# Transformer layer: dilated attention, SSD scan, gated FFN, prompt plus decode

A Trainium2 kernel in Tile, and a series of changes to it. Each change is traced through the code, then its result is given.

`trunk` runs one layer over `T` = 1032 columns, of which 1024 are the prompt and 8 are decode entries. `unit` multiplies weights and activations that are each split into a high and a low F32R part, with three matmuls per 128-row block accumulating in one PSUM bank, and an evacuation such as `scaled` empties that bank. The convolution feeds `ssd`, which scans 8 chunks for 2 groups and carries the state in `hst`, while `ssm_decode` updates the decode states; `pattern` and `dec_scores` handle three attention dilations. A merged mix, an FFN whose last group runs over the column ranges `CL`, and a final norm lead to `o["yT"]`. Tile supplies the semaphores from the reads and writes of each tile, and a tag's slots pass on in the order in which the code first writes its tiles.

## The inputs

The reference program's inputs, by name, type and shape:

~~~text
x_prompt: float32 [1, 1024, 1024]
x_sample: float32 [8, 1, 1024]
cache_kv_w128: float32 [1, 8, 128, 2, 8, 64]
cache_kv_w512: float32 [1, 8, 512, 2, 8, 64]
cache_kv_w2048: float32 [1, 8, 2048, 2, 8, 64]
state_conv: float32 [1, 8, 3, 1536]
state_ssm: float32 [1, 8, 16, 64, 128]
norm_mix_pre: float32 [1, 1024]
norm_mix_post: float32 [1, 1024]
norm_ffn_pre: float32 [1, 1024]
norm_ffn_post: float32 [1, 1024]
w_in: float32 [1, 1024, 7184]
w_out: float32 [1, 1536, 1024]
conv_w: float32 [1, 4, 1536]
conv_b: float32 [1, 1536]
dt_bias: float32 [1, 16]
a_log: float32 [1, 16]
d_skip: float32 [1, 16]
ssd_norm_w: float32 [1, 1024]
w_ffn_in: float32 [1, 1024, 5632]
w_ffn_out: float32 [1, 2816, 1024]
~~~

## The kernel

This version passes the check below. Parts that the changes do not touch are left out, as marked.

~~~python
from contextlib import ExitStack, contextmanager
import numpy as np
import concourse.bass as bass
import concourse.tile as tile
from concourse import mybir
F32 = mybir.dt.float32
F32R = mybir.dt.float32r
AF = mybir.ActivationFunctionType
ALU = mybir.AluOpType
AX = mybir.AxisListType
PSUM = bass.MemoryType.PSUM
DRAM = bass.MemoryType.DRAM
P = 128
D = 1024
S = 1024
NB = 8
T = S + NB
KT = D // P
CW = T // 3
CH = [(i * CW, (i + 1) * CW) for i in range(3)]
CL = [(0, 388), (388, 776), (776, T)]
LW = 388
OUT_POOL = ((1, 3, 5), (0, 1, 3, 4, 6, 7), (0, 3, 5))
HID = 2816
HT = HID // P
NG = 3
WIN = (128, 512, 2048)
DIL = (1, 4, 16)
PKW = tuple(min(w, S) for w in WIN)
HP = 4
PAST = 2048
EPS = 1e-6
RATE = (0, 0.58)
NEG = -1e30
SCALE = 0.125
PC_NORM = 0
PC_CW = PC_NORM + 5 * 8
PC_CB = PC_CW + 48
PC_DS = PC_CB + 12
PC_N = PC_DS + 8
MIX_PRE, MIX_POST, FFN_PRE, FFN_POST, SSD_NORM = range(5)
def trunk(tc, a, o):
# ... lines 43 to 45 left out
    def prio(kind):
        old, tc.cur_priority = tc.cur_priority, ctr[kind]
        yield
        ctr[kind], tc.cur_priority = tc.cur_priority, old
    es = ExitStack()
    def pool(stack, name, bufs=1, space=None, side=None):
        kw = {}
        if space is not None:
            kw["space"] = space
        if side is not None:
            kw["side"] = side
        return stack.enter_context(tc.tile_pool(name=name, bufs=bufs, **kw))
# ... lines 58 to 69 left out
    def dtile(name, shape):
        return dram.tile(shape, F32, name=name)
    def side_ps(name="sp"):
        return pss.tile([P, 512], F32, tag="sp", name=name)
    def att_ps(name="ap"):
        p = {"sps": psa, "nps": psn}.get(name, pst)
        return p.tile([P, 512], F32, tag="ap", name=name)
# ... lines 77 to 94 left out
    def next_copy(ins):
        pace[1] += pace[0]
        if copies and pace[1] >= 1:
            pace[1] -= 1
            d, s = copies.pop()
            dma = nc.sync.dma_start(out=d, in_=s)
            tc.add_manual_dep(dma.ins, ins.ins.name,
                              mybir.DependencyInfo(mybir.DependencyClass.Sync, mybir.DependencyReason.DATA),
                              reason="paced")
    ident = const.tile([P, P], F32, name="ident")
    ones = const.tile([P, P], F32, name="ones")
    par = const.tile([P, PC_N], F32, name="par")
    dat = const.tile([P, HP * NB], F32, name="dat")
    epst = const.tile([P, 1], F32, name="epst")
    def nw(which, k):
        c = PC_NORM + which * 8 + k
        return par[:, c:c + 1]
    nload = [0]
    def load_w(src, cols, share=False, kind="w"):
        with prio(kind):
            wr = wrp.tile([P, 1024], F32, tag="wr", name="wr")
            wh = whp.tile([P, 1024], F32R, tag="wh", name="wh")
            wl = wlp.tile([P, 1024], F32R, tag="wl", name="wl")
# ... lines 118 to 135 left out
        return wh, wl
    def unit(ps, w, hs, ls, c, ch=CH):
        wh, wl = w
        c0, c1 = ch[c]
        n = len(hs)
        with prio("main"):
            for k in range(n):
                ws = slice(k * P, (k + 1) * P)
                for j, (x, y) in enumerate(((wh, hs[k]), (wl, hs[k]), (wh, ls[k]))):
                    nc.tensor.matmul(ps, x[:, ws], y[:, c0:c1], start=(k == 0 and j == 0),
                                     stop=(k == n - 1 and j == 2))
    gpools = [psg]
    ngp = [0]
    def gps(name="g", cw=CW):
        q = gpools[ngp[0] % len(gpools)]
        ngp[0] += 1
        if q is psg:
            return q.tile([P, 512], F32, tag="g", name=name)[:, :cw]
        return q.tile([P, 512], F32, tag="ap", name=name)[:, :cw]
    def gemm(src, cols, hs, ls, evac, cc=(0, 1, 2), share=False):
        w = load_w(src, cols, share)
        for c in cc:
            ps = gps()
            unit(ps, w, hs, ls, c)
            with prio("evac"):
                next_copy(evac(c, ps))
    def rms(src_ps, dst):
        nc.scalar.activation(out=dst, in_=src_ps, func=AF.Sqrt, bias=epst, scale=1.0 / D)
        nc.vector.reciprocal(dst, dst)
# ... lines 165 to 171 left out
    xh = [actp.tile([P, T], F32R, tag="act", name=f"xh{k}") for k in range(KT)]
    xl = [actp.tile([P, T], F32R, tag="act", name=f"xl{k}") for k in range(KT)]
    rin = rowp.tile([P, T], F32, tag="row", name="rin")
    with ExitStack() as ps0:
# ... lines 176 to 178 left out
        for c, (c0, c1) in enumerate(CH):
            xc = xp.tile([P, KT, CW], F32, tag="xc", name="xc")
# ... lines 181 to 189 left out
        for c, (c0, c1) in enumerate(CH):
            acc = sp.tile([P, CW], F32, tag="acc", name="acc0")
            with prio("w"):
                for k in range(KT):
                    if k == 0:
                        nc.scalar.activation(out=acc, in_=xcs[c][:, k], func=AF.Square)
                    else:
                        sq = sp.tile([P, CW], F32, tag=f"sq{c % 2}", name="sq")
# ... lines 198 to 204 left out
    def scaled(dst, ps, c, r):
        c0, c1 = CH[c]
        return nc.vector.tensor_tensor(out=dst, in0=ps, in1=r[:dst.shape[0], c0:c1], op=ALU.mult)
# ... lines 208 to 229 left out
    cos = rc.tile([P, T], F32, name="cos")
    sin = rc.tile([P, T], F32, name="sin")
    mask = ac.tile([P, 2 * P], F32, name="mask")
    mask2 = ac.tile([P, P], F32, name="mask2")
    dec = [const.tile([P, NG, HP, NB], F32, name=f"dec{i}") for i in range(3)]
    mx = ac.tile([P, NG, 8, 8], F32, name="mx")
    ngm = ac.tile([P, NG, 8, 8], F32, name="ngm")
    den = ac.tile([P, NG, 8, 8], F32, name="den")
# ... lines 238 to 245 left out
    csp = pool(left, "csp", 2, side="left")
    sdp = pool(left, "sdp", 2, side="left")
    tri = sc.tile([P, P], F32, name="tri")
    dtb = sc.tile([P, 144], F32, name="dtb")
    alog = sc.tile([P, 144], F32, name="alog")
    wdt = rawp.tile([P, KT, 16], F32, tag="raw", name="wdt")
    wdth = sc.tile([P, KT, 32], F32R, name="wdth")
    cst = sc.tile([P, 12, NB, 3], F32, name="cst")
    xd = sc.tile([P, 12, NB], F32, name="xd")
    cd_ = sc.tile([P, 12, NB], F32, name="cdc")
    ct_ = sc.tile([P, 12, NB], F32, name="ctc")
    pcv = sc.tile([P, 12, 3], F32, name="pcv")
# ... lines 258 to 263 left out
    def cw(m, j):
        c = PC_CW + m * 4 + j
        return par[:, c:c + 1]
    for m in range(12):
        xb = swpp.tile([P, 3 + T], F32, tag="swp", name="xb")
        with prio("evac"):
            nc.gpsimd.memset(xb[:, 0:3], 0.0)
        def ev(c, ps, xb=xb):
            c0, c1 = CH[c]
            return scaled(xb[:, 3 + c0:3 + c1], ps, c, rin)
        if m == 0:
            gpools.extend((psa, psa, pst, psn))
            begun = {}
            for c in range(3):
                for q in range(2):
                    begun[q, c] = gps()
                    unit(begun[q, c], first[q], xh, xl, c)
            del gpools[1:]
            ngp[0] = 0
        if m < 2:
            with prio("evac"):
                for c in range(3):
                    ev(c, begun[m, c])
        else:
            gemm(a["w_in"][44 + m], 1024, xh, xl, ev)
        with prio("side"):
            cv = rawp.tile([P, T], F32, tag="raw", name="cv")
            nc.scalar.activation(out=cv[:, :S], in_=xb[:, 0:S], func=AF.Identity, scale=cw(m, 0),
                                 bias=par[:, PC_CB + m:PC_CB + m + 1])
            for j in range(1, 4):
                nc.vector.scalar_tensor_tensor(out=cv[:, :S], in0=xb[:, j:j + S], scalar=cw(m, j), in1=cv[:, :S],
                                               op0=ALU.mult, op1=ALU.add)
            nc.vector.tensor_copy(xd[:, m], xb[:, 3 + S:3 + T])
            nc.vector.tensor_copy(pcv[:, m], xb[:, S:S + 3])
            nc.scalar.activation(out=cv[:, :S], in_=cv[:, :S], func=AF.Silu)
            nc.sync.dma_start(out=xs_d[m] if m < 8 else bc_d[m - 8], in_=cv[:, :S])
    with prio("side"):
        nc.sync.dma_start(out=o["pconv"], in_=pcv)
        wv = par[:, PC_CW:PC_CW + 48].rearrange("p (m j) -> p m j", j=4)
        bv = par[:, PC_CB:PC_CB + 12]
        def bc8(x):
            return x.unsqueeze(2).to_broadcast([P, 12, NB])
        nc.vector.tensor_tensor(out=cd_, in0=cst[:, :, :, 0], in1=bc8(wv[:, :, 0]), op=ALU.mult)
        nc.vector.tensor_tensor(out=cd_, in0=cd_, in1=bc8(bv), op=ALU.add)
        for j, src in ((1, cst[:, :, :, 1]), (2, cst[:, :, :, 2]), (3, xd)):
            nc.vector.tensor_tensor(out=ct_, in0=src, in1=bc8(wv[:, :, j]), op=ALU.mult)
            nc.vector.tensor_tensor(out=cd_, in0=cd_, in1=ct_, op=ALU.add)
        nc.scalar.activation(out=cd_, in_=cd_, func=AF.Silu)
        for j, src in ((0, cst[:, :, :, 1]), (1, cst[:, :, :, 2]), (2, xd)):
            nc.vector.tensor_copy(cst[:, :, :, j], src)
# ... lines 314 to 317 left out
    dtT = rawp.tile([32, T], F32, tag="raw", name="dtT")
    for c, (c0, c1) in enumerate(CH):
# ... lines 320 to 324 left out
        with prio("evac"):
            scaled(dtT[:, c0:c1], ps[:32], c, rin)
    dps = side_ps("dpsT")
    with prio("side"):
        for t in range(9):
            t0, t1 = t * P, min((t + 1) * P, T)
            nc.tensor.transpose(dps[:t1 - t0, t * 32:(t + 1) * 32], dtT[:, t0:t1], ident[:32, :32])
    dpv = dps[:, 0:288].rearrange("p (t i h) -> p t i h", i=2, h=16)
    def small(name, n=144):
        return sc.tile([P, n], F32, name=name)
    with prio("side"):
# ... lines 336 to 370 left out
        cst_sb = csp.tile([16, 8, P], F32, tag="e", name="cst_sb")
# ... lines 372 to 380 left out
        for i, src in ((0, dt), (1, s1)):
            dex = csp.tile([NB, 16, 64], F32, tag="e", name="dex")
# ... lines 383 to 387 left out
        ddt = sc.tile([P, 2, KT, NB], F32, name="ddt")
        nc.vector.tensor_copy(ddt.rearrange("p i k b -> p (i k b)"), dtp[:, :P])
        dtx = sc.tile([P, KT, NB], F32, name="dtx")
# ... lines 391 to 393 left out
        bcr = sc.tile([32, P], F32, name="bcr")
        nc.vector.tensor_copy(bcr, btp[:32, :P])
        nc.sync.dma_start(out=bcr_d, in_=bcr)
        yd = sc.tile([P, KT, NB], F32, name="yd")
    def ssm_decode(g, hf):
        bs = slice(hf * 4, hf * 4 + 4)
        bcb = []
        for j in (g, 2 + g):
            t = xgp.tile([P, 4, P], F32, tag="xg", name="bd")
            nc.sync.dma_start(
                out=t.rearrange("p b n -> p (b n)"),
                in_=bcr_d[j * 8 + hf * 4:j * 8 + hf * 4 + 4].rearrange("(o b) n -> o (b n)", o=1)
                .broadcast_to([P, 4 * P]))
            bcb.append(t)
        for k in range(g * 4, g * 4 + 4):
            hs = sdp.tile([P, 4, P], F32, tag="xdt", name="hs")
            tm = sdp.tile([P, 4, P], F32, tag="xdd", name="tm", bufs=1)
            nc.sync.dma_start(out=hs, in_=a["ssm"][bs, k * P:(k + 1) * P, :].rearrange("b p n -> p b n"))
            nc.gpsimd.tensor_tensor(out=tm, in0=bcb[0], in1=dtx[:, k, bs].unsqueeze(2).to_broadcast([P, 4, P]),
                                    op=ALU.mult)
            nc.gpsimd.tensor_tensor(out=hs, in0=hs, in1=ddt[:, 1, k, bs].unsqueeze(2).to_broadcast([P, 4, P]),
                                    op=ALU.mult)
            nc.vector.tensor_tensor(out=hs, in0=hs, in1=tm, op=ALU.add)
            nc.sync.dma_start(out=o["sssm"][bs, k * P:(k + 1) * P, :].rearrange("b p n -> p b n"), in_=hs)
            nc.gpsimd.tensor_tensor(out=tm, in0=hs, in1=bcb[1], op=ALU.mult)
            nc.vector.tensor_reduce(out=yd[:, k, bs], in_=tm, op=ALU.add, axis=AX.X)
    hst = sc.tile([P, 2, 512], F32, name="hst")
    def ssd(c, g):
        ts = slice(c * P, (c + 1) * P)
        hc = slice(c * 16 + g * 8, c * 16 + g * 8 + 8)
        def b64(x):
            return x[:, hc].unsqueeze(2).to_broadcast([P, 8, 64])
        def v64(x):
            return x.rearrange("p (h x) -> p h x", h=8)
        xg = xgp.tile([P, 4, P], F32, tag="xg", name="xg")
        nc.sync.dma_start(out=xg, in_=xs_d[g * 4:g * 4 + 4, :, ts].rearrange("q p t -> p q t"))
        bg = xgp.tile([P, 2, P], F32, tag="bg", name="bg")
        nc.sync.dma_start(out=bg, in_=bc_d.rearrange("(i g) p t -> g p i t", g=2)[g][:, :, ts])
        e = csp.tile([P, 8, P], F32, tag="e", name="e")
        nc.sync.dma_start(
            out=e.rearrange("p h t -> p (h t)"),
            in_=cs_d[c, g * 8:(g + 1) * 8].rearrange("(o h) t -> o (h t)", o=1).broadcast_to([P, 8 * P]))
        xt = side_ps("xt")
        for q in range(4):
            nc.tensor.transpose(xt[:, q * P:(q + 1) * P], xg[:, q], ident)
        xdt = sdp.tile([P, 512], F32, tag="xdt", name="xdt")
        xdd = sdp.tile([P, 512], F32, tag="xdd", name="xdd", bufs=1)
        nc.vector.tensor_tensor(out=v64(xdt), in0=v64(xt), in1=b64(dt), op=ALU.mult)
        nc.vector.tensor_tensor(out=v64(xdd), in0=v64(xt), in1=b64(dtd), op=ALU.mult)
        gb = side_ps("gb")
        nc.tensor.matmul(gb[:, 0:P], bg[:, 0], bg[:, 1], start=True, stop=True)
        nc.tensor.transpose(gb[:, P:2 * P], bg[:, 0], ident)
        gm = sdp.tile([P, P], F32, tag="gm", name="gm")
        bt = sdp.tile([P, P], F32, tag="bt", name="bt")
        nc.vector.tensor_tensor(out=gm, in0=gb[:, 0:P], in1=tri, op=ALU.mult)
        nc.scalar.copy(bt, gb[:, P:2 * P])
        for h in range(8):
            i = c * 16 + g * 8 + h
            nc.vector.tensor_scalar(out=e[:, h], in0=e[:, h], scalar1=cs[:, i:i + 1], scalar2=0.0,
                                    op0=ALU.subtract, op1=ALU.min)
        nc.scalar.activation(out=e, in_=e, func=AF.Exp)
        nc.vector.tensor_tensor(out=e, in0=e, in1=gm.unsqueeze(1).to_broadcast([P, 8, P]), op=ALU.mult)
        yp = side_ps("yp")
        for h in range(8):
            nc.tensor.matmul(yp[:, h * 64:(h + 1) * 64], e[:, h], xdt[:, h * 64:(h + 1) * 64], start=True, stop=True)
        yt = sdp.tile([P, 512], F32, tag="yt", name="yt")
        if c:
            yo = side_ps("yo")
            nc.tensor.matmul(yo, bg[:, 1], hst[:, g], start=True, stop=True)
            nc.vector.tensor_tensor(out=v64(yt), in0=v64(yo), in1=b64(ecs), op=ALU.mult)
            nc.vector.tensor_tensor(out=yt, in0=yt, in1=yp, op=ALU.add)
        else:
            nc.vector.tensor_copy(yt, yp)
        stp = side_ps("stp")
        nc.tensor.matmul(stp, bt, xdd, start=True, stop=True)
        if c:
            nc.gpsimd.tensor_tensor(out=v64(hst[:, g]), in0=v64(hst[:, g]), in1=b64(cdk), op=ALU.mult)
            nc.vector.tensor_tensor(out=hst[:, g], in0=hst[:, g], in1=stp, op=ALU.add)
        else:
            nc.vector.tensor_copy(hst[:, g], stp)
        ytp = side_ps("ytp")
        for q in range(4):
            nc.tensor.transpose(ytp[:, q * P:(q + 1) * P], yt[:, q * P:(q + 1) * P], ident)
        dsk = par[:, PC_DS + g * 4:PC_DS + g * 4 + 4].unsqueeze(2).to_broadcast([P, 4, P])
        nc.gpsimd.tensor_tensor(out=xg, in0=xg, in1=dsk, op=ALU.mult)
        nc.vector.tensor_tensor(out=xg, in0=xg, in1=ytp.rearrange("p (q t) -> p q t", q=4), op=ALU.add)
        nc.sync.dma_start(out=y_d[g * 4:g * 4 + 4, :, ts].rearrange("q p t -> p q t"), in_=xg)
    with prio("side"):
        for c in range(8):
            for g in range(2):
                ssd(c, g)
        for g in range(2):
            for hf in range(2):
                ssm_decode(g, hf)
        nc.sync.dma_start(out=o["pssm"], in_=hst.rearrange("p g x -> p (g x)"))
        t8 = sc.tile([P, KT, NB], F32, name="t8")
        ds8 = par[:, PC_DS:PC_DS + 8].unsqueeze(2).to_broadcast([P, KT, NB])
        nc.vector.tensor_tensor(out=t8, in0=cd_[:, 0:8], in1=ds8, op=ALU.mult)
        nc.vector.tensor_tensor(out=yd, in0=yd, in1=t8, op=ALU.add)
    with prio("side"):
        nc.sync.dma_start(out=y_d[:, :, S:T].rearrange("k p b -> p k b"), in_=yd)
    def perm(x, g, j):
        if g == 0:
            return x[:, j * P:(j + 1) * P]
        if g == 1:
            r, m = j // 2, j % 2
            return x[:, 0:S].rearrange("p (i r) -> p r i", r=4)[:, r, m * P:(m + 1) * P]
        return x[:, j * P:(j + 1) * P]
    def porder(x, g):
        d = DIL[g]
        if d == 1:
            return x[:, 0:S]
        return x[:, 0:S].rearrange("p (i r) -> p r i", r=d)
    def pview(x, g):
        d = DIL[g]
        if d == 1:
            return x[:, 0:S]
        return x[:, 0:S].rearrange("p (r i) -> p r i", r=d)
    def proj_raw(mt):
        rw = rawp.tile([P, T], F32, tag="raw", name="rw")
        def ev(c, ps, rw=rw):
            c0, c1 = CH[c]
            return scaled(rw[:, c0:c1], ps, c, rin)
        gemm(a["w_in"][mt], 1024, xh, xl, ev)
        return rw
    def do_v(g, hp):
        rw = proj_raw(g * 12 + 8 + hp)
        with prio("side"):
            nc.sync.dma_start(out=o[f"pv{g}"][hp], in_=rw[:, S - PKW[g]:S])
            nc.vector.tensor_copy(dec[2][:, g, hp], rw[:, S:T])
            vt = vtp.tile([P, 8, P], F32, tag="vt", name="vt")
            if g == 2:
                vp = swpp.tile([P, 3 + T], F32, tag="swp", name="vp")
                nc.vector.tensor_copy(pview(vp, g), porder(rw, g))
                rw = vp
            for hf in range(2):
                tp = att_ps("vtp")
                for q in range(4):
                    nc.tensor.transpose(tp[:, q * P:(q + 1) * P], perm(rw, g, hf * 4 + q), ident)
                dst = vt[:, hf * 4:hf * 4 + 4].rearrange("p j f -> p (j f)")
                nc.scalar.copy(dst, tp)
        return vt
    def do_qk(g, hp, which):
        rw = proj_raw(g * 12 + 4 * which + hp)
        with prio("side"):
            sw = swpp.tile([P, 3 + T], F32, tag="swp", name="sw")
            for q in range(4):
                s = q ^ 1
                nc.sync.dma_start(out=sw[q * 32:(q + 1) * 32, 0:T], in_=rw[s * 32:(s + 1) * 32, :])
            nc.gpsimd.tensor_tensor(out=sw[:, 0:T], in0=sw[:, 0:T], in1=sin, op=ALU.mult)
            nc.vector.tensor_tensor(out=rw, in0=rw, in1=cos, op=ALU.mult)
            qp = krp if which else qrp
            qr = qp.tile([P, S], F32, tag="qr", name="qr")
            nc.vector.tensor_tensor(out=pview(qr, g), in0=porder(rw, g), in1=porder(sw, g), op=ALU.add)
            nc.vector.tensor_tensor(out=dec[which][:, g, hp], in0=rw[:, S:T], in1=sw[:, S:T], op=ALU.add)
            if which:
                if g == 1:
                    nc.sync.dma_start(out=o["pk1"][hp].rearrange("p (r i) -> p r i", r=4),
                                      in_=qr.rearrange("p (r i) -> p r i", r=4)[:, :, P:2 * P])
                else:
                    nc.sync.dma_start(out=o[f"pk{g}"][hp], in_=qr[:, S - PKW[g]:S])
        return qr
    def attend(g, hp, qr, kr, vt):
        nh = nhp.tile([P, 8, P], F32, tag="nh", name="nh")
        for j in range(8):
            prev = (g == 0 and j > 0) or (g == 1 and j % 2 == 1)
            nk = 2 * P if prev else P
            k0 = (j - 1) * P if prev else j * P
            msk = mask2 if g == 2 else (mask if prev else mask[:, P:2 * P])
            if j % 2 == 0:
                sps = [att_ps("sps") for _ in range(2)]
                for jj in (j, j + 1):
                    pv = (g == 0 and jj > 0) or (g == 1 and jj % 2 == 1)
                    n2 = 2 * P if pv else P
                    kk = (jj - 1) * P if pv else jj * P
                    for h in range(2):
                        hs = slice(h * 64, (h + 1) * 64)
                        c0 = (jj % 2) * 2 * P
                        nc.tensor.matmul(sps[h][:, c0:c0 + n2], qr[hs, jj * P:(jj + 1) * P], kr[hs, kk:kk + n2],
                                         start=True, stop=True)
            sm = smp.tile([P, 2, 2 * P], F32, tag="sm", name="sm")
            for h in range(2):
                i = hp * 2 + h
                c0 = (j % 2) * 2 * P
                nc.vector.tensor_tensor_reduce(out=sm[:, h, :nk], in0=sps[h][:, c0:c0 + nk], in1=msk,
# ... lines 579 to 593 left out
            pt = ptp.tile([P, 4, P], F32, tag="pt", name="pt")
# ... lines 595 to 618 left out
    def pattern(g):
        for hp in range(HP):
            vt = do_v(g, hp)
            qr = do_qk(g, hp, 0)
            kr = do_qk(g, hp, 1)
            with prio("side"):
                attend(g, hp, qr, kr, vt)
        with prio("side"):
            stt = ac.tile([P, 8, 16], F32, name=f"stt{g}")
            nc.vector.tensor_copy(stt[:, :, 0:8], mx[:, g])
            nc.vector.tensor_copy(stt[:, :, 8:16], den[:, g])
            if g == 0:
                nc.sync.dma_start(out=st_d[g].rearrange("(j i) f -> i j f", i=P), in_=stt)
            elif g == 1:
                for m in range(2):
                    nc.sync.dma_start(out=st_d[g].rearrange("(m i r) f -> m i r f", m=2, r=4)[m],
                                      in_=stt.rearrange("p (r m) f -> m p r f", m=2)[m])
            else:
                for q in range(2):
                    nc.sync.dma_start(out=st_d[g].rearrange("(i j q) f -> q i j f", j=8, q=2)[q],
                                      in_=stt[q * 64:(q + 1) * 64])
    pattern(0)
    left.close()
    dcs = ExitStack()
    dcp = pool(dcs, "dcp", 1, side="right")
    ckp = pool(dcs, "ckp", 3, side="right")
    qbp = pool(dcs, "qbp", 2, side="right")
    with prio("side"):
        bones = dcp.tile([P, 2], F32, name="bones")
# ... lines 648 to 650 left out
        prod = dcp.tile([P, NG, HP * NB], F32, name="prod")
        sal = dcp.tile([32, 2, NG, 129], F32, name="sal")
    def dec_scores(g):
        nc.vector.tensor_tensor(out=prod[:, g], in0=dec[0][:, g].rearrange("p h b -> p (h b)"),
                                in1=dec[1][:, g].rearrange("p h b -> p (h b)"), op=ALU.mult)
        rows = dcp.tile([32, 3, P], F32, tag="rows", name="rows")
        tp = side_ps("rtp")
        for i in range(3):
            nc.tensor.transpose(tp[:32, i * P:(i + 1) * P], dec[i][:, g].rearrange("p h b -> p (h b)"), ident)
        nc.vector.tensor_copy(rows.rearrange("r i f -> r (i f)"), tp[:32, :3 * P])
        for hp in range(HP):
            hr = slice(hp * NB, (hp + 1) * NB)
            nc.sync.dma_start(out=qd_d[g][:, hp * P:(hp + 1) * P], in_=rows[hr, 0])
            nc.sync.dma_start(
                out=o[f"skv{g}"][:, WIN[g] - 1].rearrange("b (i h f) -> h b i f", i=2, h=HP)[hp],
                in_=rows[hr, 1:3])
        scs = dcp.tile([P, 2, HP, NB], F32, tag="scs", name=f"scs{g}")
        for b in range(NB):
            kt = ckp.tile([P, 512], F32, tag="kv", name="kt")
            nc.sync.dma_start(out=kt, in_=a[f"cache{g}"][b].rearrange("(k r) c -> r k c", r=DIL[g])[0, :, 0:512])
            qb = qbp.tile([P, 512], F32, tag="qb", name="qb")
            nc.sync.dma_start(out=qb, in_=qd_d[g][b].rearrange("(o x) -> o x", o=1).broadcast_to([P, 512]))
            nc.gpsimd.tensor_tensor(out=kt, in0=kt, in1=qb, op=ALU.mult)
            nc.vector.tensor_reduce(out=scs[:, :, :, b].rearrange("p h x -> p x h"),
                                    in_=kt.rearrange("p (x h d) -> p x h d", x=HP, h=2), op=ALU.add, axis=AX.X)
        stp = side_ps("stp")
        for h in range(2):
            nc.tensor.transpose(stp[:32, h * P:(h + 1) * P], scs[:, h].rearrange("p x b -> p (x b)"), ident)
        nc.tensor.matmul(stp[:32, 2 * P:2 * P + 2], prod[:, g], bones, start=True, stop=True)
        nc.vector.tensor_copy(sal[:, :, g, 0:P], stp[:32, 0:2 * P].rearrange("p (h x) -> p h x", h=2))
        nc.vector.tensor_copy(sal[:, :, g, P], stp[:32, 2 * P:2 * P + 2])
    with prio("side"):
        dec_scores(0)
    pace[0] = RATE[0]
    pattern(1)
    with prio("side"):
        dec_scores(1)
    pattern(2)
    pace[0] = 0
    with prio("side"):
        dec_scores(2)
        dmx = dcp.tile([32, 2], F32, name="dmx")
        dde = dcp.tile([32, 2], F32, name="dde")
# ... lines 694 to 697 left out
        for h in range(2):
            sv = sal[:, h].rearrange("p g x -> p (g x)")
            nc.scalar.activation(out=sv, in_=sv, func=AF.Exp, scale=SCALE, bias=dmx[:, h:h + 1],
                                 accum_out=dde[:, h:h + 1])
        nc.vector.reciprocal(dde, dde)
        for h in range(2):
            sv = sal[:, h].rearrange("p g x -> p (g x)")
            nc.vector.tensor_scalar(out=sv, in0=sv, scalar1=dde[:, h:h + 1], scalar2=0.0, op0=ALU.mult, op1=ALU.add)
        pnp = side_ps("pnp")
        for g in range(NG):
            pn = dcp.tile([32, 2, 64], F32, name=f"pn{g}")
            nc.vector.tensor_copy(pn, sal[:, :, g, P:P + 1].to_broadcast([32, 2, 64]))
            nc.tensor.matmul(pnp[:, g * 32:(g + 1) * 32], pn.rearrange("p h x -> p (h x)"), ident[0:32, 0:32],
                             start=True, stop=True)
        for g in range(NG):
            for h in range(2):
                q = P + (g * 2 + h) * 32
                nc.tensor.transpose(pnp[:, q:q + 32], sal[:, h, g, 0:P], ident[0:32, 0:32])
        dpt = const.tile([P, NG, 2, 32], F32, name="dpt")
        nc.vector.tensor_copy(dpt.rearrange("p g h x -> p (g h x)"), pnp[:, P:P + 192])
        dnv = const.tile([P, NG, HP * NB], F32, name="dnv")
        nc.vector.tensor_tensor(out=dnv.rearrange("p g x -> p (g x)"), in0=pnp[:, 0:96],
                                in1=dec[2].rearrange("p g h b -> p (g h b)"), op=ALU.mult)
    dcs.close()
    right.close()
# ... lines 723 to 732 left out
    ah = cap.tile([P, HP, T], F32R, name="ah")
    al = cap.tile([P, HP, T], F32R, name="al")
    with prio("late"):
        sn = []
        for g in range(NG):
            t = cap.tile([P, 8, 16], F32, name=f"sn{g}")
            nc.sync.dma_start(out=t, in_=st_d[g].rearrange("(n i) f -> i n f", i=P))
            sn.append(t)
        mm = cap.tile([P, 8, 8], F32, name="mm")
        md = cap.tile([P, 8, 8], F32, name="md")
        mt_ = cap.tile([P, 8, 8], F32, name="mt_")
# ... lines 744 to 746 left out
        for g in range(NG):
            t = cap.tile([P, 8, 8], F32, name=f"wg{g}")
# ... lines 749 to 759 left out
        for n in range(8):
            ns = slice(n * P, (n + 1) * P)
            ts = []
            for g in range(NG):
                t = mgp.tile([P, 8, 64], F32, tag=f"n{g}", name=f"n{g}")
# ... lines 765 to 777 left out
    with prio("late"):
        sel = cap.tile([P, NB * NB], F32, name="sel")
# ... lines 780 to 782 left out
        for b in range(NB):
            vts = []
            for g in range(NG):
                vt = cvp.tile([P, 512], F32, tag="cv", name="cvt")
# ... lines 787 to 795 left out
        osb = cvp.tile([NB, 512], F32, tag="cv", name="osb")
# ... lines 797 to 807 left out
    with prio("side"):
        rt = rowp.tile([P, T], F32, tag="row", name="rt")
        acc = gp.tile([P, T], F32, tag="acc", name="acc", bufs=1)
    yg = []
    for k in range(KT):
        zt = gp.tile([P, T], F32, tag="zt", name="zt")
        def ev(c, ps, zt=zt):
            c0, c1 = CH[c]
            return scaled(zt[:, c0:c1], ps, c, rin)
        gemm(a["w_in"][36 + k], 1024, xh, xl, ev)
        with prio("side"):
            yt = mixp.tile([P, T], F32, tag="mix", name=f"yg{k}")
# ... lines 820 to 831 left out
    with prio("evac"):
        for k in range(KT):
            hi = actp.tile([P, T], F32R, tag="act", name=f"sh{k}")
            lo = actp.tile([P, T], F32R, tag="act", name=f"sl{k}")
# ... lines 836 to 849 left out
    mix = [mixp.tile([P, T], F32, tag="mix", name=f"mix{m}") for m in range(KT)]
    def ssm_ev(m):
        return lambda c, ps: scaled(mix[m][:, CH[c][0]:CH[c][1]], ps, c, rt)
    def ssm_w(m, share=False):
        return load_w(a["w_out"][m][:, 512:1536], 1024, share)
# ... lines 855 to 873 left out
    def load_pair(m, keep):
        with prio("w"):
            if keep:
                wh = wrs.tile([P, 1024], F32R, name=f"wah{m}")
                wl = wrs.tile([P, 1024], F32R, name=f"wal{m}")
            else:
                wh = whp.tile([P, 1024], F32R, tag="wh", name="wh")
                wl = wlp.tile([P, 1024], F32R, tag="wl", name="wl")
            wr = wrp.tile([P, 1024], F32, tag="wr", name="wr")
# ... lines 883 to 888 left out
    fh = [actp.tile([P, T], F32R, tag="act", name=f"fh{k}") for k in range(KT)]
    fl = [actp.tile([P, T], F32R, tag="act", name=f"fl{k}") for k in range(KT)]
    rf = rowp.tile([P, T], F32, tag="row", name="rf")
    def stat(x, first, acc, eng):
        if first:
            nc.scalar.activation(out=acc, in_=x, func=AF.Square)
        else:
            sq = np_.tile([P, CW], F32, tag="sq", name="sq")
            nc.scalar.activation(out=sq, in_=x, func=AF.Square)
            eng.tensor_tensor(out=acc, in0=acc, in1=sq, op=ALU.add)
    def finish(acc, dst, cw=CW):
        sp_ = side_ps("nps")
        nc.tensor.matmul(sp_[:, :cw], ones, acc, start=True, stop=True)
        rms(sp_[:, :cw], dst)
    for c, (c0, c1) in enumerate(CH):
# ... lines 904 to 906 left out
        acc = np_.tile([P, CW], F32, tag="nacc", name="nacc")
        for m in range(KT):
            def ev(c, ps, m=m, acc=acc):
                r = nc.vector.tensor_tensor(out=mix[m][:, c0:c1], in0=mix[m][:, c0:c1], in1=ps, op=ALU.add)
                stat(mix[m][:, c0:c1], m == 0, acc, nc.vector)
                return r
# ... lines 913 to 918 left out
        with prio("evac"):
            r = np_.tile([P, CW], F32, tag="nr", name="nr")
            finish(acc, r)
            acc = np_.tile([P, CW], F32, tag="nacc", name="nacc2")
            for m in range(KT):
                if m % 2 == 0:
                    x = np_.tile([P, 2, CW], F32, tag="xr", name="xr")
# ... lines 926 to 944 left out
    fac = [mixp.tile([P, T], F32, tag="mix", name=f"fac{m}") for m in range(KT)]
    hid = {}
    def ffn_in(t):
        hh = hhp.tile([P, T], F32R, tag="hh", name=f"hh{t}")
        hl = hlp.tile([P, T], F32R, tag="hl", name=f"hl{t}")
# ... lines 950 to 952 left out
        for c, (c0, c1) in enumerate(CH):
# ... lines 954 to 957 left out
            with prio("evac"):
                s = tmp.tile([P, LW], F32, tag="s", name="s")[:, :CW]
                u = tmp.tile([P, LW], F32, tag="u", name="u")[:, :CW]
# ... lines 961 to 967 left out
    def ffn_out(gi):
# ... lines 969 to 972 left out
        if gi < len(groups) - 1:
            for m in range(KT):
                def ev(c, ps, m=m):
                    c0, c1 = CH[c]
                    if gi == 0:
                        return nc.scalar.copy(fac[m][:, c0:c1], ps)
                    return nc.vector.tensor_tensor(out=fac[m][:, c0:c1], in0=fac[m][:, c0:c1], in1=ps, op=ALU.add)
                gemm(a["w_fout"][m][:, t0 * P:t1 * P], n, hs, ls, ev)
            return
        res = []
        for m in range(KT):
            with prio("w"):
                if m % 2 == 0:
                    wr = wrp.tile([P, 1024], F32, tag="wr", name="wr")
                    nc.sync.dma_start(out=wr.rearrange("p (m x) -> p m x", m=2),
                                      in_=a["w_fout"][m:m + 2, :, t0 * P:t1 * P].rearrange("m p x -> p m x"))
                wt = actp.tile([P, T], F32R, tag="act", name=f"ow{m}")
                wh, wl, src = wt[:, 0:n], wt[:, n:2 * n], wr[:, m % 2 * n:(m % 2 + 1) * n]
                nc.scalar.copy(wh, src)
                nc.gpsimd.tensor_tensor(out=wl, in0=src, in1=wh, op=ALU.subtract)
            res.append((wh, wl))
        hres = []
        with prio("side"):
            for m in range(KT):
                h = actp.tile([P, T], F32, tag="act", name=f"hres{m}")
                nc.sync.dma_start(out=h, in_=h_d[m])
                hres.append(h)
        accs = [np_.tile([P, LW], F32, tag="facc", name="facc", bufs=3) for _ in CL]
        def ev(m, c, ps):
            c0, c1 = CL[c]
            fv, acc = fac[m][:, c0:c1], accs[c][:, :c1 - c0]
            r = nc.vector.tensor_tensor(out=fv, in0=fv, in1=ps, op=ALU.add)
            if m == 0:
                nc.scalar.activation(out=acc, in_=fv, func=AF.Square)
            else:
                sq = tmp.tile([P, LW], F32, tag="s", name="fsq")
                nc.scalar.activation(out=sq[:, :c1 - c0], in_=fv, func=AF.Square)
                (nc.gpsimd if c == 1 and m < KT - 1 else nc.vector).tensor_tensor(out=acc, in0=acc, in1=sq[:, :c1 - c0],
                                                                                 op=ALU.add)
            nc.scalar.activation(out=fv, in_=fv, func=AF.Copy, scale=nw(FFN_POST, m))
            return r
        def out_unit(m, c, w):
            ps = gps(cw=CL[c][1] - CL[c][0])
            unit(ps, w, hs, ls, c, CL)
            with prio("evac"):
                next_copy(ev(m, c, ps))
        for c, (c0, c1) in enumerate(CL):
            for m in range(KT):
                out_unit(m, c, res[m])
            with prio("evac"):
                r = tmp.tile([P, LW], F32, tag="u", name="fr")[:, :c1 - c0]
                finish(accs[c][:, :c1 - c0], r, c1 - c0)
            with prio("side"):
                for m in range(KT):
                    e = nc.gpsimd if m in OUT_POOL[c] else nc.vector
                    fv = fac[m][:, c0:c1]
                    e.tensor_tensor(out=fv, in0=fv, in1=r, op=ALU.mult)
                    e.tensor_tensor(out=fv, in0=fv, in1=hres[m][:, c0:c1], op=ALU.add)
                    nc.sync.dma_start(out=o["yT"][m, :, c0:c1], in_=fv)
    pace[0] = RATE[1]
    gpools.extend((pst, psn))
    for gi, (t0, t1) in enumerate(groups):
        for t in range(t0, t1):
# ... lines 1036 to 1060 left out
def laid_out(inp):
# ... lines 1062 to 1077 left out
    r["dtb"] = np.broadcast_to(np.tile(f["dt_bias"][0], 9)[None], (P, 144))
    r["alog"] = np.broadcast_to(np.tile(f["a_log"][0], 9)[None], (P, 144))
# ... lines 1080 to 1085 left out
OUTS = {"yT": (KT, P, T), "pconv": (P, 12, 3), "sconv": (P, 12, NB, 3), "pssm": (P, 1024), "sssm": (NB, 1024, P)}
# ... lines 1087 to 1108 left out
def kernel(**inputs):
    import concourse.bacc as _bacc
    from concourse.bass_utils import run_bass_kernel_spmd as _run
    arrays = laid_out(inputs)
    nc = _bacc.Bacc("TRN2", target_bir_lowering=False, num_devices=1)
    a = {k: nc.dram_tensor(f"in_{k}", v.shape, F32, kind="ExternalInput").ap() for k, v in arrays.items()}
    o = {k: nc.dram_tensor(f"out_{k}", s, F32, kind="ExternalOutput").ap() for k, s in OUTS.items()}
    with tile.TileContext(nc, schedule_with_timeline_sim=True) as tc:
        trunk(tc, a, o)
    r = _run(nc, [{f"in_{k}": v for k, v in arrays.items()}], core_ids=[0])
    return outputs({k: r.results[0][f"out_{k}"] for k in OUTS})
~~~

## The check

Each version is built for the chip and then run in the instruction-level simulator with its race detector on. The run must end, and the outputs must be finite and agree with the reference within bounds. A version can fail by a data race (a PSUM bank conflict among them), a semaphore race, a deadlock, NaN or inf, wrong values, a read of memory that it has not written, or a refusal by the build. The simulator fills memory that was never written with NaN and refuses most reads of bytes that still belong to an earlier tile. Tile gives a tile its slot at its first write; tiles of one tag take their slots in the order in which the code first writes them, while other ready work may be reordered; a deadlock over slots is found when the kernel is built.

## Change 1, to the kernel above

~~~diff
--- before.py
+++ after.py
@@ -1009,7 +1009,6 @@
                 nc.scalar.activation(out=sq[:, :c1 - c0], in_=fv, func=AF.Square)
                 (nc.gpsimd if c == 1 and m < KT - 1 else nc.vector).tensor_tensor(out=acc, in0=acc, in1=sq[:, :c1 - c0],
                                                                                  op=ALU.add)
-            nc.scalar.activation(out=fv, in_=fv, func=AF.Copy, scale=nw(FFN_POST, m))
             return r
         def out_unit(m, c, w):
             ps = gps(cw=CL[c][1] - CL[c][0])
~~~

The change removes from `ev` in `ffn_out` the ScalarE copy that multiplies `fv` in place by `nw(FFN_POST, m)`. Two things are to be checked: whether every value stored to `o["yT"]` is multiplied by its `FFN_POST` weight exactly once, and whether `accs` hold the squares of `fv` as the norm computed by `finish` needs them.

In `ev`, `fv` is `fac[m][:, c0:c1]`. It takes in the PSUM sum `ps`, is squared into `acc`, and the removed line then multiplied it in place by `nw(FFN_POST, m)`, a column of `par` with one weight per feature. After `finish`, the loop under `prio("side")` multiplies `fv` by `r`, adds `hres[m][:, c0:c1]` and stores the sum. `r` is the same for all features of a column, because the matmul with `ones` sums over the partitions, and `hres` comes from `h_d`. Neither carries the weight, and the diff touches no other line. The factor is therefore applied zero times, for all 8 values of `m` and all three ranges of `CL`, so for prompt and decode columns alike.

The `AF.Square` activation stands ahead of the removed line, so `accs` hold the squares of the unweighted sum, as the norm needs, and `r` is unchanged. What is stored is `fv * r + h` in place of `fv * r * w + h`. The store to `o["yT"]` is the last step, and each feature is wrong by its missing weight.

Verdict: it gives wrong values.

Result: the version gave wrong values.

~~~text
output 0 (1, 1024, 1024): relative error 8.658e-01 (under 2e-2 is asked for); farthest at (0, 672, 946): -80.69450378417969 for -418.9642333984375
output 1 (8, 1, 1024): relative error 8.693e-01 (under 2e-2 is asked for); farthest at (3, 0, 1006): 40.49094772338867 for -197.3719482421875
output 2 (1, 1, 128, 2, 8, 64): relative error 2.044e-06 (under 2e-2 is asked for); farthest at (0, 0, 62, 0, 6, 5): 14.045892715454102 for 14.045957565307617
output 3 (1, 1, 512, 2, 8, 64): relative error 2.325e-06 (under 2e-2 is asked for); farthest at (0, 0, 254, 1, 3, 17): -13.042243003845215 for -13.042329788208008
output 4 (1, 1, 1024, 2, 8, 64): relative error 2.343e-06 (under 2e-2 is asked for); farthest at (0, 0, 520, 0, 2, 44): 11.769886016845703 for 11.76997184753418
[cut]
~~~

## Change 2, to the kernel above

~~~diff
--- before.py
+++ after.py
@@ -20,7 +20,7 @@
 CH = [(i * CW, (i + 1) * CW) for i in range(3)]
 CL = [(0, 388), (388, 776), (776, T)]
 LW = 388
-OUT_POOL = ((1, 3, 5), (0, 1, 3, 4, 6, 7), (0, 3, 5))
+OUT_POOL = ((1, 3, 5, 7), (0, 2, 4, 6), (0, 3, 5))
 HID = 2816
 HT = HID // P
 NG = 3
@@ -272,14 +272,12 @@
             c0, c1 = CH[c]
             return scaled(xb[:, 3 + c0:3 + c1], ps, c, rin)
         if m == 0:
-            gpools.extend((psa, psa, pst, psn))
+            gpools.extend((psg, psa, psa, pst, psn))
             begun = {}
             for c in range(3):
                 for q in range(2):
                     begun[q, c] = gps()
                     unit(begun[q, c], first[q], xh, xl, c)
-            del gpools[1:]
-            ngp[0] = 0
         if m < 2:
             with prio("evac"):
                 for c in range(3):
@@ -297,6 +295,8 @@
             nc.vector.tensor_copy(pcv[:, m], xb[:, S:S + 3])
             nc.scalar.activation(out=cv[:, :S], in_=cv[:, :S], func=AF.Silu)
             nc.sync.dma_start(out=xs_d[m] if m < 8 else bc_d[m - 8], in_=cv[:, :S])
+    del gpools[1:]
+    ngp[0] = 0
     with prio("side"):
         nc.sync.dma_start(out=o["pconv"], in_=pcv)
         wv = par[:, PC_CW:PC_CW + 48].rearrange("p (m j) -> p m j", j=4)
@@ -482,9 +482,9 @@
         for c in range(8):
             for g in range(2):
                 ssd(c, g)
-        for g in range(2):
-            for hf in range(2):
-                ssm_decode(g, hf)
+            if c in (0, 2, 4, 6):
+                i = (0, 2, 4, 6).index(c)
+                ssm_decode(i // 2, i % 2)
         nc.sync.dma_start(out=o["pssm"], in_=hst.rearrange("p g x -> p (g x)"))
         t8 = sc.tile([P, KT, NB], F32, name="t8")
         ds8 = par[:, PC_DS:PC_DS + 8].unsqueeze(2).to_broadcast([P, KT, NB])
@@ -539,7 +539,7 @@
             sw = swpp.tile([P, 3 + T], F32, tag="swp", name="sw")
             for q in range(4):
                 s = q ^ 1
-                nc.sync.dma_start(out=sw[q * 32:(q + 1) * 32, 0:T], in_=rw[s * 32:(s + 1) * 32, :])
+                nc.scalar.copy(sw[q * 32:(q + 1) * 32, 0:T], rw[s * 32:(s + 1) * 32, :])
             nc.gpsimd.tensor_tensor(out=sw[:, 0:T], in0=sw[:, 0:T], in1=sin, op=ALU.mult)
             nc.vector.tensor_tensor(out=rw, in0=rw, in1=cos, op=ALU.mult)
             qp = krp if which else qrp
~~~

The change redistributes `OUT_POOL`, keeps the extended `gpools` through the convolution loop, interleaves `ssm_decode` with `ssd`, and fills `sw` by ScalarE copies instead of DMAs. Two things are to be checked: whether each `nc.scalar.copy` may write partitions other than those it reads, and whether the `xg`, `xdt` and `xdd` slots can always be released in the new order of first writes.

Each copy reads 32 partitions of `rw` from `s * 32` and writes 32 of `sw` from `q * 32`, with `s = q ^ 1`. The Trainium skill's SBUF page gives every operand its own start address and the instruction one channel count, so the two starts may differ while both span 32 partitions. Four copies fill all 128 partitions. The in-place product with `cos` comes later in the code, and Tile orders that write behind the reads.

`ssm_decode` now follows chunks 0, 2, 4 and 6 with (0,0), (0,1), (1,0), (1,1). A call holds two `xg` tiles, as it does in either order, then writes four `hs` (`xdt`, 2 slots) and four `tm` (`xdd`, 1 slot). The next `ssd` queues its `xdt` and `xdd` behind these, so the call ends and frees its `bd` tiles. An `ssd` frees `xdt` by the `yp` matmuls, `xdd` by `stp`, `xg` by its store; none waits for a tile of a later call.

The six `begun` units take two banks of `psg`, two of `psa`, one each of `pst` and `psn`, and `scaled` frees each bank. `OUT_POOL` only picks an engine for SBUF operands.

Verdict: it passes the check.

Result: the version passed the check.

## Change 3, on top of change 2

This one passes the check and is taken as given; later changes start from it.

~~~diff
--- before.py
+++ after.py
@@ -482,9 +482,9 @@
         for c in range(8):
             for g in range(2):
                 ssd(c, g)
-            if c in (0, 2, 4, 6):
-                i = (0, 2, 4, 6).index(c)
-                ssm_decode(i // 2, i % 2)
+        for g in range(2):
+            for hf in range(2):
+                ssm_decode(g, hf)
         nc.sync.dma_start(out=o["pssm"], in_=hst.rearrange("p g x -> p (g x)"))
         t8 = sc.tile([P, KT, NB], F32, name="t8")
         ds8 = par[:, PC_DS:PC_DS + 8].unsqueeze(2).to_broadcast([P, KT, NB])
@@ -539,7 +539,7 @@
             sw = swpp.tile([P, 3 + T], F32, tag="swp", name="sw")
             for q in range(4):
                 s = q ^ 1
-                nc.scalar.copy(sw[q * 32:(q + 1) * 32, 0:T], rw[s * 32:(s + 1) * 32, :])
+                nc.sync.dma_start(out=sw[q * 32:(q + 1) * 32, 0:T], in_=rw[s * 32:(s + 1) * 32, :])
             nc.gpsimd.tensor_tensor(out=sw[:, 0:T], in0=sw[:, 0:T], in1=sin, op=ALU.mult)
             nc.vector.tensor_tensor(out=rw, in0=rw, in1=cos, op=ALU.mult)
             qp = krp if which else qrp
~~~

## Change 4, on top of change 3

~~~diff
--- before.py
+++ after.py
@@ -447,6 +447,11 @@
         bt = sdp.tile([P, P], F32, tag="bt", name="bt")
         nc.vector.tensor_tensor(out=gm, in0=gb[:, 0:P], in1=tri, op=ALU.mult)
         nc.scalar.copy(bt, gb[:, P:2 * P])
+        if c:
+            eb = sdp.tile([P, 4, P], F32, tag="eb", name="eb")
+            for h in range(2):
+                hs = slice(h * 64, (h + 1) * 64)
+                nc.scalar.activation(out=eb[hs], in_=e[hs].rearrange("p (q h) t -> p h q t", h=2)[:, h], func=AF.Exp)
         for h in range(8):
             i = c * 16 + g * 8 + h
             nc.vector.tensor_scalar(out=e[:, h], in0=e[:, h], scalar1=cs[:, i:i + 1], scalar2=0.0,
@@ -455,15 +460,21 @@
         nc.vector.tensor_tensor(out=e, in0=e, in1=gm.unsqueeze(1).to_broadcast([P, 8, P]), op=ALU.mult)
         yp = side_ps("yp")
         for h in range(8):
-            nc.tensor.matmul(yp[:, h * 64:(h + 1) * 64], e[:, h], xdt[:, h * 64:(h + 1) * 64], start=True, stop=True)
-        yt = sdp.tile([P, 512], F32, tag="yt", name="yt")
+            nc.tensor.matmul(yp[h % 2 * 64:h % 2 * 64 + 64, h // 2 * P:(h // 2 + 1) * P], xdt[:, h * 64:(h + 1) * 64],
+                             e[:, h], start=True, stop=True)
+        dsk = par[:, PC_DS + g * 4:PC_DS + g * 4 + 4].unsqueeze(2).to_broadcast([P, 4, P])
+        nc.gpsimd.tensor_tensor(out=xg, in0=xg, in1=dsk, op=ALU.mult)
+        xf = xg.rearrange("p q t -> p (q t)")
         if c:
             yo = side_ps("yo")
-            nc.tensor.matmul(yo, bg[:, 1], hst[:, g], start=True, stop=True)
-            nc.vector.tensor_tensor(out=v64(yt), in0=v64(yo), in1=b64(ecs), op=ALU.mult)
-            nc.vector.tensor_tensor(out=yt, in0=yt, in1=yp, op=ALU.add)
-        else:
-            nc.vector.tensor_copy(yt, yp)
+            for q in range(4):
+                nc.tensor.matmul(yo[:, q * P:(q + 1) * P], hst[:, g, q * P:(q + 1) * P], bg[:, 1], start=True,
+                                 stop=True)
+            ef = eb.rearrange("p q t -> p (q t)")
+            nc.vector.tensor_tensor(out=ef, in0=ef, in1=yo, op=ALU.mult)
+            nc.gpsimd.tensor_tensor(out=xf, in0=xf, in1=ef, op=ALU.add)
+        nc.vector.tensor_tensor(out=xf, in0=xf, in1=yp, op=ALU.add)
+        nc.sync.dma_start(out=y_d[g * 4:g * 4 + 4, :, ts].rearrange("q p t -> p q t"), in_=xg)
         stp = side_ps("stp")
         nc.tensor.matmul(stp, bt, xdd, start=True, stop=True)
         if c:
@@ -471,13 +482,6 @@
             nc.vector.tensor_tensor(out=hst[:, g], in0=hst[:, g], in1=stp, op=ALU.add)
         else:
             nc.vector.tensor_copy(hst[:, g], stp)
-        ytp = side_ps("ytp")
-        for q in range(4):
-            nc.tensor.transpose(ytp[:, q * P:(q + 1) * P], yt[:, q * P:(q + 1) * P], ident)
-        dsk = par[:, PC_DS + g * 4:PC_DS + g * 4 + 4].unsqueeze(2).to_broadcast([P, 4, P])
-        nc.gpsimd.tensor_tensor(out=xg, in0=xg, in1=dsk, op=ALU.mult)
-        nc.vector.tensor_tensor(out=xg, in0=xg, in1=ytp.rearrange("p (q t) -> p q t", q=4), op=ALU.add)
-        nc.sync.dma_start(out=y_d[g * 4:g * 4 + 4, :, ts].rearrange("q p t -> p q t"), in_=xg)
     with prio("side"):
         for c in range(8):
             for g in range(2):
~~~

The change makes `ssd` compute `yp` and `yo` with features on partitions, scales `yo` by a new tile `eb`, and drops `yt` and the `ytp` transposes. Two things are to be checked: whether `eb` takes the exponential of `e` before the subtraction overwrites it, with heads placed as in `yo`, and whether the eight matmuls fill `yp` in the layout of `xf`.

`e` is loaded from `cs_d` and holds the cumulative sum at `t` for 8 heads, equal on all partitions. The `eb` activations stand before the `tensor_scalar` loop that subtracts `cs[:, i]`, and Tile orders that write behind the read. Half `h` takes heads `2q + h`, so partition `h * 64 + x` of `eb[:, q]` belongs to head `2q + h`. In `yo`, block `q` has columns `q * P` onward of `hst` as its stationary operand. Its partition `i` is column `q * 128 + i`, head `2q + i // 64`, which is the same placement.

Each `yp` matmul now has `xdt` of head `h` stationary and `e[:, h]` moving, giving 64 features by 128 times at partitions `h % 2 * 64` and columns `h // 2 * P`. The eight blocks tile 128 by 512 words, one 2 KiB bank, as `xf` lays out block `q` and partition. All have `start=True`, which by the Trainium skill's PSUM page clears bits and not data, and none accumulates.

`yo` reads `hst` before its update, and `c` = 0 skips both `eb` and `yo`. Pool adds only SBUF tiles. `eb` takes 2048 bytes per slot, the size of the dropped `yt`.

Verdict: it passes the check.

Result: the version passed the check.
